# A change to a kernel

A Trainium2 kernel in raw Bass. Each change is traced through the code before it is run; then its result is given, and at the end why.

## The inputs

From the reference program:

~~~python
D_MODEL = 1024
BATCH = 1
SEQ = 512
DEPTH = 1
SB_HEADS = 8
SB_HEAD_DIM = 64
SB_WIDTH = SB_HEADS * SB_HEAD_DIM
Q_BLOCK = 128
CONV_GROUPS = 8
CONV_GROUP_DIM = 64
CONV_WIDTH = CONV_GROUPS * CONV_GROUP_DIM
CONV_KSIZE = 3
N_BRANCHES = 2
N_GROUPS = 4
EXPERTS_PER_GROUP = 8
N_EXPERTS = N_GROUPS * EXPERTS_PER_GROUP
TOP_K_IN_GROUP = 2
D_EXPERT = 256
NORM_EPS = 1e-6
IN_SIZES = (SB_WIDTH, SB_WIDTH, SB_WIDTH, CONV_WIDTH, CONV_WIDTH, CONV_WIDTH, D_MODEL, D_MODEL)
IN_PROJ_WIDTH = sum(IN_SIZES)
IN_SPLITS = tuple(int(s) for s in np.cumsum(IN_SIZES)[:-1])
GRID_W = 64
CTX_LEN = 256
EPS = 1e-6
N_HEADS = 8
N_KV_HEADS = 2
HEAD_DIM = 64
AXIS_ROPE_DIM = HEAD_DIM // 2
ROPE_THETA = 10000.0
HY_DIM = D_MODEL // 2
HY_ORDER = 2
HY_SHORT = 3
HY_EMB_BANDS = 16
HY_EMB_DIM = 1 + 2 * HY_EMB_BANDS
HY_FFN = 64
HY_FAST_DECAY = 0.3
HY_SLOW_DECAY = 1.5
HY_TARGET = 1e-2
Q_DIM = N_HEADS * HEAD_DIM
KV_DIM = N_KV_HEADS * HEAD_DIM
HY_COLS = (HY_ORDER + 1) * HY_DIM
def setup_inputs(seed=0):
    out = dict(first_inputs(seed))
    for name, value in second_inputs(seed + 1).items():
        if name != "x":
            out[name + "_2"] = value
    return out
def setup_inputs(seed=0):
    import zlib
    import numpy as np
    out = dict(_drawn_inputs(seed))
    spreads = {}
    factors = {'k_norm_g': 3.023,
     'b_router_group': 3.774,
     'b_router_expert': 2.779,
     'ctx_2': 3.385,
     'ada_b_2': 2.683,
     'norm_mix_g_2': 6.455,
     'norm_ffn_g_2': 28.336,
     'q_norm_g_2': 36.821,
     'k_norm_g_2': 38.227,
     'hy_conv_b_2': 6.514,
     'hf_b1_2': 7.449,
     'hf_b2_2': 6.213,
     'hf_b3_2': 4.853,
     'hf_freq_2': 8.0,
     'final_norm_g_2': 7.887}
    for name, (base, spread) in spreads.items():
        noise = np.random.default_rng([zlib.crc32(name.encode()), seed]).standard_normal(out[name].shape)
        drawn = base * np.exp(spread * noise) if base else spread * noise
        out[name] = __import__('jax').numpy.asarray(drawn.astype(out[name].dtype))
    for name, factor in factors.items():
        out[name] = (out[name] * factor).astype(out[name].dtype)
    return out
~~~

## The kernel

This version passes the check below. Parts that the changes do not touch are left out, as marked.

~~~python
import math
import numpy as np
import concourse.bass as bass
from concourse import mybir
S = 512
D = 1024
EPS = 1e-6
BIG = 1.0e30
PCOLS = {}
_n = 0
for _name, _w in [("g1", 8), ("gf1", 8), ("qg1", 1), ("kg1", 1), ("cw", 12), ("rb", 36), ("ab", 48),
                  ("g2", 8), ("gf2", 8), ("gfin", 8), ("qg2", 1), ("kg2", 1), ("hcw", 36), ("hcb", 12),
# ... lines 13 to 20 left out
    def wait_ge(self, sem, n):
        if n > self.had.get(id(sem), 0):
            self.had[id(sem)] = n
            self.eng.wait_ge(sem, n)
class Slots:
    def __init__(self, full, n):
        self.free, self.full_sem = list(range(n)), full
        self.count, self.let_go = [0] * n, [None] * n
        self.order, self.at = [], {}
    def take(self, key, n_dma=1):
        i = self.free.pop(0)
        self.count[i] += 16 * n_dma
        self.at[key] = (i, (self.full_sem[i], self.count[i]), self.let_go[i])
        self.order.append(key)
    def drop(self, key, sem, value):
        i = self.at[key][0]
# ... lines 37 to 51 left out
def program(nc, A, out):
# ... lines 53 to 59 left out
    MUL, ADD, SUB, MAX = ALU.mult, ALU.add, ALU.subtract, ALU.max
# ... lines 61 to 63 left out
    with ctx:
        v, a, t, g = nc.vector, nc.scalar, nc.tensor, nc.gpsimd
        def sb(name, cols, dt=f32, stack=None, side=None):
            return (stack or ctx).enter_context(nc.sbuf_tensor(name, [128, cols], dt, side=side))
        def sem(name):
            return ctx.enter_context(nc.semaphore(name))
        s = {n: sem("s_" + n) for n in (
            "const par tid z_v zd x0 x1 x2 x3 nsq nmm nv nw h_v pj_mm pj_a hn_v cv sc_a ada_v ada_mm ada_a att_mm att_a att_v "
            "mg_mm mg_v op_mm op_v wr rt_mm rt_v rt_a ht_mm ht_a hd mi_mm mi_a mi_v mu_mm mu_a mu_v mt_mm mm_v md_mm md_a md_v "
# ... lines 73 to 77 left out
            "w0 w1 w2 w3 w4 w5 ph_a ph_v").split()}
# ... lines 79 to 81 left out
        WL = [sb(f"Wr{i}", 4096, f32r, parts, "right")[:, :] for i in range(4)]
        parts.close()
        X = sb("X", 8 * S)[:, :].rearrange("p (k n) -> p k n", k=8)
        W = [sb(f"W{i}", 4096, f32, ring, "right")[:, :] for i in range(4)]
# ... lines 86 to 88 left out
        MODS = sb("mods", 136)
        TID = sb("tid", 4, u32)
        NX = sb("nx", 1, u32)
        parts = ExitStack()
        HP1 = sb("hr", 8 * S, f32r, parts)[:, :].rearrange("p (k n) -> p k n", k=8)
# ... lines 94 to 99 stand in the diff
        NA = 46
        arena = sb("arena", NA * S, f32, early)
        ft = [sb(f"ft{i}", S, f32, early)[:, :] for i in range(2)]
        bank = [ctx.enter_context(nc.psum_tensor(f"P{i}", [128, 512], f32))[:, :] for i in range(8)]
# ... lines 104 to 107 left out
        def reg(at, n):
            assert at + n <= NA
            return arena[:, at * S:(at + n) * S]
        def tiles(at, n):
            return reg(at, n).rearrange("p (k n) -> p k n", k=n)
# ... lines 113 to 115 left out
        def par(name, i=None):
            lo, hi = PCOLS[name]
            return PAR[:, lo:hi] if i is None else PAR[:, lo + i:lo + i + 1]
        ident, ones, blk, iota = cst("ident"), cst("ones"), cst("blk"), cst("iota")
        SQ, NM, NR, NW = [TMP[:, 0:S], TMP[:, S:2 * S]], TMP[:, 2 * S:3 * S], TMP[:, 3 * S:4 * S], TMP[:, 4 * S:5 * S]
        k8 = lambda ap: ap.rearrange("p (k n) -> p k n", k=8)
        k4 = lambda ap: ap.rearrange("p (k n) -> p k n", k=4)
        k2 = lambda ap: ap.rearrange("p (k n) -> p k n", k=2)
        Q, K, V, AT = tiles(0, 4), tiles(4, 4), tiles(8, 4), tiles(12, 4)
        CB, CC, CU = tiles(16, 4), tiles(20, 4), tiles(24, 4)
        GA, GB = tiles(28, 8), tiles(36, 8)
# ... lines 127 to 137 left out
        WR = k8(small(8 * 36))
# ... lines 139 to 159 left out
        XT = [k8(reg(22 + 2 * i, 2)) for i in range(2)]
# ... lines 161 to 163 left out
        W.append(reg(8, 8))
        W.append(HF)
        GYX = [reg(8 + 2 * i, 2) for i in range(4)]
        GY = [(GX[0], GX[1]), (GX[2], GYX[0]), (GYX[1], GYX[2]), (GYX[3], GX[1])]
        CX = HC = k8(reg(38, 4))
# ... lines 169 to 193 left out
        ORDER1 += [("mg", n) for n in range(16)]
        for n in range(12):
            at = ORDER1.index(("ada", n))
            ORDER1.insert(at + 2, ("sum", n))
# ... lines 198 to 205 left out
        for p in range(40):
            if 20 <= p < 24:
                pj_evac.append((s["cv"], 5 * (p - 20) + 1))
# ... lines 209 to 212 left out
        slots = Slots([s[f"w{i}"] for i in range(6)], 6)
        for i in (4, 5):
            slots.free.remove(i)
        PJ_W = ["q", "k", "v", "cb", "cc", "cu", "ga0", "ga1", "gb0", "gb1"]
# ... lines 217 to 221 left out
        for kind, i, *_ in ORDER1:
# ... lines 223 to 237 left out
            if kind == "mg" and i % 8 == 0:
                slots.take(("mg", i // 8))
            if kind == "mg" and i % 8 == 7:
                slots.drop(("mg", i // 8), s["mg_mm"], i + 1)
        for half in range(2):
            slots.take(("op", half))
            slots.drop(("op", half), s["op_mm"], 4 * half + 4)
        slots.free.append(5)
        slots.let_go[5] = (s["ht_mm"], 8)
        slots.free.append(4)
        slots.let_go[4] = (s["hd"], 64)
# ... lines 249 to 276 left out
            slots.drop(("g2", i), s["gt_mm"], 4 * i + 4)
        for i in range(2):
            slots.take(("m2", i))
            slots.drop(("m2", i), s["m2_mm"], 8 * i + 8)
        for i in range(2):
# ... lines 282 to 288 stand in the diff
        def pj_hi(u):
            return HIV if u in (4, 5) else HIG if u < 12 else k8(WL[3])
        def pj_half(u):
            i = slots.at[PJ_W[u // 2]][0]
            cols = slice(256 * (u % 2), 256 * (u % 2) + 256)
            return k8(W[i])[:, :, cols], pj_hi(u)[:, :, cols], k8(WL[i])[:, :, cols]
# ... lines 295 to 303 left out
        slot = {key: W[x[0]] for key, x in slots.at.items()}
        def layer_step(i):
# ... lines 306 to 308 left out
            return ("dma", 0) if n == 0 else ("ctx", 0) if n == 1 else (("mm", "v", "sin")[(n - 2) % 3], (n - 2) // 3) if n < 11 else ("dma", 1)
# ... lines 310 to 313 left out
        RAW = [sb(f"raw{i}", 2048, f32, None, "right")[:, :] for i in range(2)]
        YT = [RAW[q // 2][:, 1024 * (q % 2):1024 * (q % 2) + 1024] for q in range(4)]
        UG = [sb(f"ug{i}", 1024, f32, None, "right")[:, :] for i in range(4)]
        HS = k8(UG[0])
        early.close()
        PART = [[sb(f"part{i}{p}", 2048, f32r)[:, :] for p in range(2)] for i in range(2)]
# ... lines 320 to 328 left out
        def wreg(at, n):
            assert at + n <= 32
            return WA[:, at * S:(at + n) * S]
# ... lines 332 to 338 left out
        hk = lambda lo: SMALL[:, lo:lo + 128].rearrange("p (h k) -> p h k", h=8)
# ... lines 340 to 343 left out
        POS, PLO = (SMALL[:, lo:lo + 128].bitcast(u32).rearrange("p (h k) -> p h k", h=8) for lo in (896, 1152))
# ... lines 345 to 365 left out
        for kind, c, half in UNIT:
# ... lines 367 to 373 left out
        for kind, c, half in UNIT:
# ... lines 375 to 378 left out
        behind = {1: "ex", 4: "sm", 8: "tx", 12: "gt"}
# ... lines 380 to 392 left out
        for kind in behind.values():
# ... lines 394 to 419 left out
        def vector_program(eng):
            dve = Port(eng)
            def tt(out_, in0, in1, op):
                return v.tensor_tensor(out=out_, in0=in0, in1=in1, op=op)
# ... lines 424 to 443 left out
            def low_half(u):
                if u < 20:
                    raw, hi, lo = pj_half(u)
                    dve.wait_ge(s["ph_a"], hi_part(u))
                    tt(lo, raw, hi.bitcast(f32), SUB).then_inc(s["ph_v"], 1)
            for k in range(1, 8):
                dve.wait_ge(s["ph_a"], k + 1)
                if k >= 2:
                    dve.wait_ge(s["ph_v"], k - 1)
                tt(NW, NW if k >= 2 else SQ[0], SQ[k % 2], ADD).then_inc(s["ph_v" if k < 7 else "nsq"], 1)
# ... lines 454 to 458 left out
            for k in range(8):
                dve.wait_ge(s["ph_a"], 10 + k)
                tt(HP1[:, k, :], H[:, k, :], HP0[:, k, :].bitcast(f32), SUB).then_inc(s["ph_v"], 1)
# ... lines 462 to 470 left out
            def attention(h, ph):
                Z, E = ZB[h % 2], EB[h % 2]
                if ph == 0:
                    dve.wait_ge(s["att_a"], AA0[h, 0] + 7)
# ... lines 475 to 479 left out
                if ph == 1:
                    for i in range(4):
# ... lines 482 to 485 left out
                        dve.wait_ge(s["att_mm"], x + 1)
                        tt(z, z, b[:, 0:n], SUB).then_inc(s["att_v"], 1)
                        dve.wait_ge(s["att_v"], AV0[h, 1] + 2 * i + 1)
                        tt(z[:, 0:128], z[:, 0:128], cst("nmask"), ADD).then_inc(s["att_v"], 1)
            def conv(p):
                c = p - 20
                b, cu, y = bank[p % 2], CC[:, c, :], CU[:, c, :]
                dve.wait_ge(s["pj_mm"], p + 1)
                dve.wait_ge(*pj_evac[16 + c])
                tt(cu, cu, b, MUL).then_inc(s["cv"], 1)
                dve.wait_ge(s["cv"], 5 * c + 1)
                ts(y, cu, par("cw", 8 + c), None, MUL).then_inc(s["cv"], 1)
                dve.wait_ge(s["cv"], 5 * c + 2)
                stt(y[:, 1:S], cu[:, 0:S - 1], par("cw", 4 + c), y[:, 1:S], MUL, ADD).then_inc(s["cv"], 1)
                dve.wait_ge(s["cv"], 5 * c + 3)
                stt(y[:, 2:S], cu[:, 0:S - 2], par("cw", c), y[:, 2:S], MUL, ADD).then_inc(s["cv"], 1)
                dve.wait_ge(s["cv"], 5 * c + 4)
                tt(y, y, CB[:, c, :], MUL).then_inc(s["cv"], 1)
            def merge(n, ga, gb, mm, done, gates):
                gg, c = (ga if n < 8 else gb), n % 8
                dve.wait_ge(s[mm], n + 1)
                dve.wait_ge(*gates(n))
                tt(gg[:, c, :], gg[:, c, :], mg_bank[n % 4], MUL).then_inc(s[done], 1)
# ... lines 509 to 525 stand in the diff
            for w in range(2):
                stt(G2[:, 8 * w:8 * w + 8], MOD[:, 8:16, w], 1.0, par("g2"), ADD, MUL).then_inc(s["ada_v"], 1)
            stt(GF2, MOD[:, 32:40, 0], 1.0, par("gf2"), ADD, MUL).then_inc(s["ada_v"], 1)
            n_rt = [0]
            def rt(ins, name=None):
                n_rt[0] += 1
                ins.then_inc(s["rt_v"], 1)
                if name:
                    mark[name] = n_rt[0]
            def rt_wait():
# ... lines 536 to 549 stand in the diff
            rt(tt(LGT[0:36, :], bank[6][0:36, :], NR[0:36, :], MUL), "lgt")
            def scale_rows(lo, hi):
                for k in range(lo, hi):
                    stt(H[:, k, :], X[:, k, :], par("gf1", k), NR, MUL, MUL).then_inc(s["h_v"], 1)
            scale_rows(0, 2)
# ... lines 555 to 557 left out
            rt(tt(LG, k4(bank[6][:, 0:144]), par("rb").unsqueeze(1).broadcast_to([128, 4, 36]), ADD))
# ... lines 559 to 583 left out
            rt(tt(ND[:, :, 0:1], V8[:, :, 1:2], V8[:, :, 0:1], SUB), "nd")
# ... lines 585 to 599 left out
            rt(v.tensor_copy(RK, k4(bank[6][:, 0:128])))
# ... lines 601 to 613 left out
            rt(tt(CU2, CUM, OVF, SUB))
# ... lines 615 to 617 left out
            rt(stt(CU2, CU2, NP - 1.0, par("half"), ADD, SUB))
# ... lines 619 to 629 left out
            for n_, src in enumerate((SL, TL)):
# ... lines 631 to 665 left out
            def tile_in(i):
                dve.wait_ge(s["mi_mm"], 2 * i + 2)
                dve.wait_ge(s["mu_mm"], i - 1)
                v.tensor_copy(XT[i % 2][:, 4:8, :], k4(bank[1])).then_inc(s["mi_v"], 1)
# ... lines 670 to 673 left out
            def layers(step):
# ... lines 675 to 679 left out
                if kind == "v":
# ... lines 681 to 684 left out
                    at = 7 * li
# ... lines 686 to 688 left out
                    dve.wait_ge(s["ly_v"], at + 1)
                    ts(n_, u, 1.0 / (2.0 * math.pi), magic, MUL, ADD).then_inc(s["ly_v"], 1)
                    dve.wait_ge(s["ly_v"], at + 2)
                    ts(n_, n_, -magic, None, ADD).then_inc(s["ly_v"], 1)
                    for m, x in enumerate((c1, c2, c3)):
                        dve.wait_ge(s["ly_v"], at + 3 + m)
                        stt(u, n_, -x, u, MUL, ADD).then_inc(s["ly_v"], 1)
                    dve.wait_ge(s["ly_v"], at + 6)
# ... lines 697 to 715 left out
            with eng.If(more > 0):
                x = Port(eng, dve.had)
                for j in range(NX_):
                    x.wait_ge(s["xp"], 6 * j + 2)
                    v.tensor_copy(XT[0][:, 4:8, :], k4(bank[1])).then_inc(s["xv"], 1)
# ... lines 721 to 735 left out
            def combine(q):
# ... lines 737 to 742 left out
                for c in range(2):
                    xs = X[:, 4 * c:4 * c + 4, q * 128:(q + 1) * 128]
                    dve.wait_ge(s["cb_mm"], 2 * q + c + 1)
                    tt(xs, xs, k4(bank[(2, 6)[c]]), ADD).then_inc(s["cb_v"], 1)
# ... lines 747 to 773 left out
            def filters(kind, o, i=0):
                at = 25 * o
                if kind == "fc":
                    fw, bw = SB_[:, i, :], DB_[:, i, :]
                    dec = k4(slot["f2"][:, 2048:4096])
                    dve.wait_ge(*full["f2"])
                    dve.wait_ge(s["md_mm"], 2 * NP)
                    dve.wait_ge(s["fl_mm"], at + 2 * i + 1)
                    fl_inc(tt(fw, bank[4], dec[:, i, :], MUL), ("bf", o, i))
                    dve.wait_ge(s["fl_mm"], at + 2 * i + 2)
# ... lines 784 to 789 left out
                if kind == "fs":
                    dve.wait_ge(s["fl_mm"], at + 16)
# ... lines 792 to 834 left out
            def short(n, dst):
                c, raw = n % 4, SQ[n % 2]
                w = lambda j: par("hcw", j * 12 + n)
                dve.wait_ge(s["hp_a"], n + 1)
                ts(dst, raw, w(1), par("hcb", n), MUL, ADD).then_inc(s["hp_v"], 1)
                dve.wait_ge(s["hp_v"], 3 * n + 1)
                stt(dst[:, 1:S], raw[:, 0:S - 1], w(0), dst[:, 1:S], MUL, ADD).then_inc(s["hp_v"], 1)
                dve.wait_ge(s["hp_v"], 3 * n + 2)
                stt(dst[:, 0:S - 1], raw[:, 1:S], w(2), dst[:, 0:S - 1], MUL, ADD).then_inc(s["hp_v"], 1)
            def spectrum(o):
                for f in range(4):
# ... lines 846 to 859 left out
                    tt(yc, yc, p, SUB).then_inc(s["sp_v"], 1)
# ... lines 861 to 911 left out
            def low(n):
                if n < len(UNIT):
# ... lines 914 to 916 left out
                    hi, lo = PART[n % 2]
                    tt(lo, RAW[n % 2], hi.bitcast(f32), SUB).then_inc(s["un_lo"], 1)
            norm(18, 1.0 / D, S)
            n_h2 = 0
            for k in range(9):
# ... lines 922 to 926 left out
                if k:
                    dve.wait_ge(s["hr_a"], k)
                    stt(HR[1][:, k - 1, :], H2[:, k - 1, :], MOD[:, 23 + k, 0:1], HR[0][:, k - 1, :].bitcast(f32), ADD, SUB).then_inc(s["h2_v"], 1)
# ... lines 930 to 957 left out
            def best_pairs(q, n):
# ... lines 959 to 968 left out
                elif n < 16:
                    if n == 11:
                        at = 0
# ... lines 972 to 1073 left out
            def weights(x, n):
# ... lines 1075 to 1079 left out
                at = 1 + 5 * x
                if n == 0:
# ... lines 1082 to 1085 left out
                    dve.wait_ge(s["wg_v"], at)
# ... lines 1087 to 1089 left out
                else:
                    dve.wait_ge(s["wg_v"], at + 2)
                    for i, y in enumerate((oa, ob, oc)):
                        tt(two(y), two(O1), rows(GT[i]), MUL).then_inc(s["wg_v"], 1)
            def weighted(n):
# ... lines 1095 to 1098 left out
                for i in range(5):
# ... lines 1100 to 1102 left out
                    if i:
                        dve.wait_ge(s["ge_a"], 4 * n + i)
                        dve.wait_ge(s["gm_v"], 8 * n + GM[i - 1])
                        tt(GE[n % 2][1][:, i - 1, :], GIN[n % 2][:, i - 1, :], GE[n % 2][0][:, i - 1, :].bitcast(f32), SUB).then_inc(s["gm_v"], 1)
# ... lines 1107 to 1144 left out
        def scalar_program(eng):
            act = Port(eng)
            def squares(c, srcs, n, ready=None):
                for i, src in enumerate(srcs):
                    g_ = NOFF[c] + i
                    if ready:
                        act.wait_ge(*ready(i))
# ... lines 1152 to 1163 left out
            for k in range(8):
                act.wait_ge(s[f"x{k // 2}"], 16)
                if k >= 2:
                    act.wait_ge(s["ph_v"], max(1, k - 2))
                a.activation(SQ[k % 2], X[:, k, :], ACT.Square).then_inc(s["ph_a"], 1)
            root(0, S)
            def high_half(u):
                if u < 20:
                    raw, hi, lo = pj_half(u)
                    act.wait_ge(*full[PJ_W[u // 2]])
                    for x in pj_free(u):
                        act.wait_ge(*x)
                    a.activation(hi, raw, ACT.Copy).then_inc(s["ph_a"], 1)
            high_half(0)
            for k in range(8):
                act.wait_ge(s["h_v"], k + 1)
                a.activation(HP0[:, k, :], H[:, k, :], ACT.Copy).then_inc(s["ph_a"], 1)
            def project(p):
# ... lines 1182 to 1184 left out
                dst = ((Q, K, V, CB, CC)[p // 4] if p < 20 else GA if p < 32 else GB)[:, c if p < 20 else (p - 24) % 8, :]
                if p >= 32:
                    act.wait_ge(s["att_mm"], 72)
                a.activation(dst, b, ACT.Sigmoid if p >= 24 else ACT.Copy).then_inc(s["pj_a"], 1)
# ... lines 1189 to 1196 left out
            def attention(h, ph):
                j, po = h // 2, 64 * (h % 2)
                Z, E = ZB[h % 2], EB[h % 2]
                if ph == 0:
                    for i in range(4):
                        n = 512 - 128 * i
                        x = AX0[h, 0] + i
                        act.wait_ge(s["att_mm"], x + 1)
                        if h >= 2:
                            act.wait_ge(s["att_mm"], AX0[h - 2, 2] + 1)
                        a.activation(Z[:, OFF[i]:OFF[i] + n], bank[2 + x % 4][:, 0:n], ACT.Copy, scale=0.125).then_inc(s["att_a"], 1)
                    act.wait_ge(s["att_a"], AA0[h, 0] + 4)
                    a.activation(E, Z, ACT.Abs).then_inc(s["att_a"], 1)
                    act.wait_ge(s["att_a"], AA0[h, 0] + 5)
                    a.activation(E, E, ACT.Exp, scale=-1.0).then_inc(s["att_a"], 1)
                    act.wait_ge(s["att_a"], AA0[h, 0] + 6)
                    a.activation(E, E, ACT.Ln, bias=1.0).then_inc(s["att_a"], 1)
                if ph == 1:
                    act.wait_ge(s["att_v"], AV0[h, 1] + 8)
                    a.activation(Z, Z, ACT.Exp).then_inc(s["att_a"], 1)
                if ph == 2:
# ... lines 1218 to 1223 stand in the diff
                if kind == "att":
                    attention(*i)
# ... lines 1226 to 1243 stand in the diff
            for q in range(4):
                a.activation(EX[:, q, 0:4], L8[:, q, 0:4], ACT.Exp, bias=NM4[:, q, 0:1], accum_out=SM[:, q, 0:1]).then_inc(s["rt_a"], 1)
            act.wait_ge(s["rt_v"], mark["nd"])
            a.activation(ND[:, :, 1:2], ND[:, :, 0:1], ACT.Exp).then_inc(s["rt_a"], 1)
            for x in range(8):
                q, c = x % 4, x // 4
                act.wait_ge(s["ht_mm"], x + 1)
                a.activation(HT[:, q, c * 512:(c + 1) * 512], bank[2 + x % 4], ACT.Copy).then_inc(s["ht_a"], 1)
# ... lines 1252 to 1254 left out
            def tile_in(i):
                act.wait_ge(s["mi_mm"], 2 * i + 1)
                act.wait_ge(s["mu_mm"], i - 1)
                a.activation(XT[i % 2][:, 0:4, :], k4(bank[0]), ACT.Copy).then_inc(s["mi_a"], 1)
            def tile_up(i):
                act.wait_ge(s["mu_mm"], i + 1)
                act.wait_ge(s["mt_mm"], i - 1)
# ... lines 1262 to 1268 stand in the diff
                    a.dma_start(FW2[0:64, :], A["hf_w2"]).then_inc(s["lay"], 16)
                    a.dma_start(FW3[0:64, :], A["hf_w3"]).then_inc(s["lay"], 16)
                if kind == "ctx":
                    squares(10, [CX[:, k, :] for k in range(8)], 256, lambda i: (s["cx"], 16))
# ... lines 1273 to 1288 left out
            for i in range(NP):
# ... lines 1290 to 1293 left out
                a.activation(YS[i % 3][:, 0:512], bank[5], ACT.Copy).then_inc(s["md_a"], 1)
# ... lines 1295 to 1303 left out
            with eng.If(more > 0):
# ... lines 1305 to 1308 left out
                for j in range(NX_):
                    i = NP + j
                    x.wait_ge(s["xp"], 6 * j + 1)
                    a.activation(XT[0][:, 0:4, :], k4(bank[0]), ACT.Copy).then_inc(s["xa"], 1)
# ... lines 1313 to 1316 left out
                    a.activation(YS[0][:, 0:512], bank[5], ACT.Copy).then_inc(s["xa"], 1)
# ... lines 1318 to 1321 left out
            def keys(kind, i=0):
                if kind == "hx":
                    act.wait_ge(s["cb_v"], 16)
                    act.wait_ge(s["kv_mm"], 1)
                    a.activation(KK[:, 512:768], bank[0][:, 0:256], ACT.Copy).then_inc(s["kk_a"], 1)
                    act.wait_ge(s["kv_mm"], 2)
                    a.activation(VV[:, 4:6, :], bank[1][:, 0:256].rearrange("p (k n) -> p k n", n=128), ACT.Copy).then_inc(s["kk_a"], 1)
# ... lines 1329 to 1335 left out
                if kind == "k1":
                    act.wait_ge(s["kp_mm"], 1)
                    a.activation(KK[:, 0:512], bank[2], ACT.Copy).then_inc(s["kk_a"], 1)
                    squares(13, [KK[:, 0:512]], 512, lambda i: (s["kk_a"], 3))
                    root(13, 512)
                if kind == "v1":
                    act.wait_ge(s["kp_mm"], 2)
                    a.activation(VV[:, 0:4, :], bank[0].rearrange("p (k n) -> p k n", n=128), ACT.Copy).then_inc(s["kk_a"], 1)
                if kind == "qq" and 1 <= i < 5:
                    c = i - 1
                    act.wait_ge(s["kp_mm"], 3 + c)
                    a.activation(QQ[:, c, :], bank[(1, 2, 0, 1)[c]], ACT.Copy).then_inc(s["kk_a"], 1)
# ... lines 1348 to 1367 left out
            def raw_part(n):
                act.wait_ge(s["hp_mm"], n + 1)
                act.wait_ge(s["hp_v"], 3 * (n - 1))
                a.activation(SQ[n % 2], bank[n % 2], ACT.Copy).then_inc(s["hp_a"], 1)
            def to_tokens(n, dst):
                act.wait_ge(s["tt_mm"], n + 1)
                a.activation(dst[:, n % 4, :], bank[2 + n % 2], ACT.Copy).then_inc(s["tt_a"], 1)
# ... lines 1375 to 1390 left out
            for it in range(33):
# ... lines 1392 to 1400 left out
                if it:
# ... lines 1402 to 1406 left out
                    a.activation(PT[:, 0:4, q * 128:(q + 1) * 128], k4(bank[4]), ACT.Copy).then_inc(s["tr_a"], 1)
                    if q == 3:
                        act.wait_ge(s["pv_mm"], h + 1)
                        a.activation(A2[po:po + 64, j, :], bank[6][po:po + 64, :], ACT.Copy).then_inc(s["pv_a"], 1)
            def high(n):
# ... lines 1412 to 1416 left out
                a.activation(PART[n % 2][0], RAW[n % 2], ACT.Copy).then_inc(s["un_hi"], 1)
# ... lines 1418 to 1429 left out
            for i in range(8):
                if i:
                    high(i + 1)
                for j in range(2):
                    f = 2 * i + j
                    act.wait_ge(s["fx_mm"], f + 1)
                    a.activation(QP[:, f, :], bank[f % 2], ACT.Copy).then_inc(s["fx_a"], 1)
            for c in range(2):
                act.wait_ge(s["hs_mm"], c + 1)
                a.activation(HT0[:, 512 * c:512 * c + 512], bank[2 + c], ACT.Copy).then_inc(s["hs_a"], 1)
            def scores(q):
                for x in range(4):
# ... lines 1442 to 1444 left out
                    a.activation(SC1[:, 4 * x:4 * x + 4, :], bank[2 + x % 2].rearrange("p (i n) -> p i n", i=4), ACT.Copy).then_inc(s["sc2_a"], 1)
# ... lines 1446 to 1448 left out
            def columns(q):
                if q:
                    qs = slice(q * 128 - 128, q * 128)
                    act.wait_ge(s["tx_mm"], q + 1)
                    for dst, lo in ((I1T, 0), (I2T, 128)):
                        a.activation(dst[:, qs, :], bank[5][:, lo:lo + 128].unsqueeze(2).broadcast_to([128, 128, 2]), ACT.Copy).then_inc(s["tk_a"], 1)
            def weights(x, n):
# ... lines 1456 to 1458 left out
                for f in range(2):
# ... lines 1460 to 1463 left out
                    a.activation(wv[:, :, h0:h0 + 4].rearrange("p i t -> p t i"),
                                 bank[4 + f].rearrange("p (t i) -> p t i", t=4), ACT.Copy).then_inc(s["wg_a"], 1)
# ... lines 1466 to 1479 left out
            def first_parts(n):
# ... lines 1481 to 1485 left out
                for i in range(4):
                    act.wait_ge(s["gm_v"], 8 * n + GM[i])
                    act.wait_ge(s["vd_mm"], 6 * (n - 1))
                    a.activation(GE[n % 2][0][:, i, :], GIN[n % 2][:, i, :], ACT.Copy).then_inc(s["ge_a"], 1)
# ... lines 1490 to 1510 left out
            for half in range(2):
                for q in (0, 2):
# ... lines 1513 to 1518 left out
                    a.activation(YT[q][:, 512 * half:512 * half + 512], b, ACT.Copy).then_inc(s["hs_a"], 1)
            squares(19, [X[:, k, :] for k in range(8)], S, lambda i: (s["y2_v"], i + 1))
            root(19, S)
        def tensor_program(eng):
# ... lines 1523 to 1530 left out
            def project(p):
                b, wh, wl = bank[p % 2], pj_hi(p // 2), k8(WL[slots.at[PJ_W[p // 4]][0]])
# ... lines 1533 to 1535 left out
                pe.wait_ge(s["ph_v"], lo_part(5 if 8 <= p < 12 else p // 2))
                for k in range(8):
                    cols = slice(c * 128, (c + 1) * 128)
                    if 8 <= p < 12:
                        t.matmul(b, HP0[:, k, cols], wh[:, k, :], start=k == 0, stop=False)
                        t.matmul(b, HP0[:, k, cols], wl[:, k, :], start=False, stop=False)
                        ins = t.matmul(b, HP1[:, k, cols], wh[:, k, :], start=False, stop=k == 7)
                    else:
                        t.matmul(b, wh[:, k, cols], HP0[:, k, :], start=k == 0, stop=False)
                        t.matmul(b, wh[:, k, cols], HP1[:, k, :], start=False, stop=False)
                        ins = t.matmul(b, wl[:, k, cols], HP0[:, k, :], start=False, stop=k == 7)
# ... lines 1547 to 1551 left out
            wh, wl = pj_hi(0), k8(WL[slots.at["q"][0]])
            for x, (w, h) in enumerate(((wh, HP0), (wh, HP1), (wl, HP0))):
                for k in range(8):
                    if x == 0:
                        pe.wait_ge(s["ph_a"], 10 + k)
                    if x == 1:
                        pe.wait_ge(s["ph_v"], 7 + k)
                    if x == 2:
                        pe.wait_ge(s["ph_v"], lo_part(0))
# ... lines 1561 to 1568 left out
            def att_free(x):
                h, ph, i = att_x[x]
                return (s["att_v"], AV0[h, 1] + 2 * i + 1) if ph == 1 else (s["att_a"], AA0[h, ph] + i + 1)
            def attention(h, ph):
                j, po = h // 2, 64 * (h % 2)
                Z, E = ZB[h % 2], EB[h % 2]
                for i in range(4) if ph < 2 else range(1):
# ... lines 1576 to 1579 left out
                    if ph == 0:
                        pe.wait_ge(s["hn_v"], 5 + j)
                        t.matmul(b[:, 0:n], K[po:po + 64, j, i * 128:(i + 1) * 128], Q[po:po + 64, j, i * 128:512],
                                 start=True, stop=True).then_inc(s["att_mm"], 1)
                    if ph == 1:
# ... lines 1585 to 1589 left out
                        ins.then_inc(s["att_mm"], 1)
                    if ph == 2:
                        pe.wait_ge(s["att_a"], AA0[h, 1] + 1)
# ... lines 1593 to 1595 left out
                        ins.then_inc(s["att_mm"], 1)
            def modulation(n):
                if n < 12:
                    w = k8(slot["ada", n])
                    pe.wait_ge(*full["ada", n])
                    pe.wait_ge(s["sc_a"], 1)
                    pe.wait_ge(s["ada_a"], n)
                    for k in range(8):
                        lo = 32 * (k % 4)
                        ins = t.matmul(bank[6][lo:lo + 32, :], SCP[:, 32 * k:32 * k + 32], w[:, k, :], start=k < 4, stop=k >= 4)
                    ins.then_inc(s["ada_mm"], 1)
                if n:
# ... lines 1608 to 1610 left out
                    for c in range(4):
                        at = 8 * (n - 1) + 2 * c
                        ins = t.matmul(bank[7][:, at:at + 2], ADR[:, c * 128:(c + 1) * 128], SEL[:, 0:2], start=True, stop=True)
                    ins.then_inc(s["ada_mm"], 1)
            def merge(n, key, srcs, banks, mm):
                w = k4(slot[key, n // 8])
                pe.wait_ge(*full[key, n // 8])
                c = n % 8
                for k in range(4):
                    ins = t.matmul(banks[n % 4], w[:, k, c * 128:(c + 1) * 128], srcs[n // 8][:, k, :], start=k == 0, stop=k == 3)
                ins.then_inc(s[mm], 1)
            for kind, *i in ORDER1:
# ... lines 1623 to 1628 left out
                elif kind == "mg":
                    n = i[0]
                    pe.wait_ge(s["att_a"], 72)
                    if n >= 4:
# ... lines 1633 to 1640 stand in the diff
                    if n >= 2:
                        pe.wait_ge(s[evac], n - 1)
                    for k in range(8):
# ... lines 1644 to 1651 stand in the diff
                pe.wait_ge(s["op_v"], k + 1)
                ins = t.matmul(bank[6][0:36, :], WR[:, k, :], X[:, k, :], start=k == 0, stop=k == 7)
                if k == 7:
# ... lines 1655 to 1661 stand in the diff
            t.matmul(bank[7], ones, NW, start=True, stop=True).then_inc(s["nmm"], 1)
            pe.wait_ge(s["rt_v"], mark["lgt"])
            for q in range(4):
                ins = t.transpose(bank[6][:, q * 36:(q + 1) * 36], LGT[0:36, q * 128:(q + 1) * 128], ident[0:36, 0:36])
            ins.then_inc(s["rt_mm"], 1)
            pe.wait_ge(s["mg_v"], 23)
# ... lines 1668 to 1697 left out
            def tile_up(i):
# ... lines 1699 to 1701 left out
                for x in range(2):
                    pe.wait_ge(*full["up", 2 * i + x])
                for k in range(8):
                    for x in range(2):
                        xs, w = slice(64 * x, 64 * x + 64), k8(slot["up", 2 * i + x])
                        ins = t.matmul(bank[2 + i % 2][xs, :], XT[i % 2][:, k, xs], w[:, k, :], start=k == 0, stop=k == 7)
                ins.then_inc(s["mu_mm"], 1)
            def layers(kind, li):
                if kind == "ctx":
                    norm(10, ones, 256)
                if kind == "mm":
# ... lines 1713 to 1717 left out
            pe.wait_ge(s["op_v"], 8)
# ... lines 1719 to 1722 left out
            for i in range(NP):
# ... lines 1724 to 1728 left out
                pe.wait_ge(*full["down", i])
                pe.wait_ge(s["mm_v"], i + 1)
                for c in range(2):
                    pe.wait_ge(s["md_v" if c else "md_a"], i)
                    for k in range(2):
                        for x in range(2):
                            xs, w = slice(64 * x, 64 * x + 64), k2(slot["down", i][:, 2048 * x:2048 * x + 2048])
# ... lines 1736 to 1768 left out
            def keys(kind, i=0):
                w = slot["kv"][:, 0:2048].rearrange("p (k n) -> p k n", k=8)
                if kind == "kv":
                    pe.wait_ge(*full["kv"])
# ... lines 1773 to 1808 left out
                if kind == "qq":
                    if i < 4:
                        w = k8(slot["q2"])
                        pe.wait_ge(*full["q2"])
# ... lines 1813 to 1822 left out
            def filters(kind, o, i=0):
# ... lines 1824 to 1841 left out
                if kind == "ff":
                    FC, FS = k4(slot["f1"][:, 0:2048]), k4(slot["f1"][:, 2048:4096])
                    pe.wait_ge(*full["f1"])
# ... lines 1845 to 1864 left out
            def hy_part(n):
                w = k8(slot["hy", n // 4])
                pe.wait_ge(*full["hy", n // 4])
# ... lines 1868 to 1873 left out
            def to_tokens(n, src, ready):
                pe.wait_ge(s["hp_v"], ready)
# ... lines 1876 to 1923 left out
            def gate_half(n):
                c = n // 2
                w = k8(slot["g2", c // 4])
                if n % 2 == 0:
                    pe.wait_ge(*full["g2", c // 4])
# ... lines 1929 to 1972 left out
            def from_features(n, f, j, lo=0):
                wh, wl = (k8(x) for x in PART[n % 2])
# ... lines 1975 to 2055 left out
            for kind, n in V_STEPS:
# ... lines 2057 to 2061 left out
                for half in range(2):
                    unit = v_unit[n] + half
                    wh, wl = (k4(x) for x in PART[unit % 2])
# ... lines 2065 to 2144 left out
        def sync_program(eng):
            sp = Port(eng)
            def load(key, pieces):
# ... lines 2148 to 2150 left out
                for lo, hi, view, src in pieces:
                    nc.sync.dma_start(view(W[i][:, lo:hi]), src).then_inc(s[f"w{i}"], 16)
            def cols(w, lo, n=512):
# ... lines 2154 to 2225 left out
            def chunk(n):
# ... lines 2227 to 2231 left out
                nc.sync.dma_start(GIN[n % 2], k4(Ad[n])).then_inc(s[f"gin{n % 2}"], 16)
# ... lines 2233 to 2268 left out
def constants():
# ... lines 2270 to 2289 left out
    ar, ac = row[:, None] * inv, col[:, None] * inv
# ... lines 2291 to 2306 left out
def layout(I):
    c = np.ascontiguousarray
    def cols(x):
# ... lines 2310 to 2362 left out
~~~

## The check

Each version is built for the chip and then run in the instruction-level simulator with its race detector on. The run must end, and the outputs must be finite and agree with the reference within bounds. A version can fail by a data race, a semaphore race, a deadlock, NaN or inf, wrong values, a read of memory that it has not written, or a refusal by the build. The simulator fills memory that was never written with NaN and refuses most reads of bytes that still belong to an earlier tile. The race detector takes semaphore waits and drains, with what follows from them, as order. Queue order serves between TensorE's matmuls and transposes, except in the row-tile case below; on another engine it does not order a compute instruction's write after an earlier compute instruction's read, whatever the distance. It also counts as data races, when nothing orders them, two engines on one PSUM bank and 32-partition quadrant, reads included; two matmuls from different row tiles of one tiling mode into one bank and quadrant; and two Pool instructions in which different Q7 cores both read or both write the same 16 partitions, the cores being counted from each operand's start partition. A wait on an engine's compute instruction covers its earlier compute instructions. Most reads of SBUF or PSUM bytes last written under another tensor's name are refused, padding included.

## Change 1, to the kernel above

~~~diff
--- before.py
+++ after.py
@@ -94,6 +94,10 @@
         AR = sb("ar", 46 * S, f32r, parts)
         HIV = AR[:, 16 * S:24 * S].rearrange("p (k n) -> p k n", k=8)
         HIG = AR[:, 28 * S:36 * S].rearrange("p (k n) -> p k n", k=8)
+        ar = lambda at, n: AR[:, at * S:(at + n) * S].rearrange("p (k n) -> p k n", k=n)
+        BH, BL = (ar(8, 4), ar(4, 4)), (ar(12, 4), ar(24, 4))
+        GH, GL = ar(36, 8), ar(28, 8)
+        HIM = [AR[:, (16 + 4 * i) * S:(20 + 4 * i) * S] for i in range(2)]
         parts.close()
         HF = sb("H", 8 * S, f32, early)[:, :]
         H = HF.rearrange("p (k n) -> p k n", k=8)
@@ -282,7 +286,25 @@
             slots.take(("o2", i))
             slots.drop(("o2", i), s["o2_mm"], 4 * i + 4)
         full = {key: x[1] for key, x in slots.at.items()}
-        PA1, PV1 = 36, 34
+        seq_a = [("br", b, c) for b in (1, 0) for c in range(4)] + [("w", 0), ("w", 1)]
+        seq_v = list(seq_a)
+        AT_MERGE_A, AT_MERGE_V = {}, {}
+        for n in range(16):
+            AT_MERGE_A[n] = [("w", n // 4 + 1)] * (n in (4, 8, 12)) + [("ga", n - 9)] * (n > 8)
+            AT_MERGE_V[n] = [("w", n // 4 + 1)] * (n in (5, 9, 13)) + [("ga", n - 10)] * (n > 9)
+            seq_a += AT_MERGE_A[n]
+            seq_v += AT_MERGE_V[n]
+        seq_a += [("ga", 7), ("w", 5), ("sq", 0), ("sq", 1), ("w", 6), ("sq", 2), ("sq", 3), ("w", 7)] + [("sq", k) for k in range(4, 8)]
+        seq_v += [("ga", 6), ("ga", 7), ("w", 5), ("sq", 1), ("w", 6), ("sq", 2), ("sq", 3), ("w", 7)] + [("sq", k) for k in range(4, 7)]
+        HA = {x: 37 + i for i, x in enumerate(seq_a)}
+        HV = {x: 35 + i for i, x in enumerate(seq_v)}
+        def half_of(u):
+            key = ("mg", u // 2) if u < 4 else ("op", u // 2 - 2)
+            k, view = (4, k4) if u < 4 else (8, k8)
+            i, n = slots.at[key][0], 2048 // k
+            cols = slice(n * (u % 2), n * (u % 2) + n)
+            return key, view(W[i])[:, :, cols], view(HIM[u % 2]), view(WL[i])[:, :, cols]
+        half_free = lambda u: [("mg_mm", 4 * (u - 2) + 4)] if 2 <= u < 6 else [("op_mm", 2 * (u - 6) + 2)] if u >= 6 else [("cv", 20)]
         hi_part = lambda u: 9 if u == 0 else 17 + u
         lo_part = lambda u: 15 + u
         n_slot3 = slots.let_go_pj
@@ -509,17 +531,31 @@
                 if n >= 8:
                     dve.wait_ge(s[done], MGV[n])
                     tt(ga[:, c, :], ga[:, c, :], gg[:, c, :], ADD).then_inc(s[done], 1)
+            def low_part(x):
+                dve.wait_ge(s["ph_a"], HA[x])
+                if x[0] == "w":
+                    key, raw, hi, lo = half_of(x[1])
+                elif x[0] == "br":
+                    raw, hi, lo = (AT, CU)[x[1]][:, x[2], :], BH[x[1]][:, x[2], :], BL[x[1]][:, x[2], :]
+                else:
+                    raw, hi, lo = GA[:, x[1], :], GH[:, x[1], :], GL[:, x[1], :]
+                tt(lo, raw, hi.bitcast(f32), SUB).then_inc(s["ph_v"], 1)
             for kind, *i in ORDER1:
                 if kind == "att":
                     attention(*i)
                 elif kind == "mg":
                     mg_bank = bank[2:6]
                     merge(i[0], GA, GB, "mg_mm", "mg_v", lambda n: pj_evac[24 + n])
+                    for x in AT_MERGE_V[i[0]]:
+                        low_part(x)
                 elif kind == "pj":
                     if i[0] % 2 and i[0] > 13:
                         low_half(i[0] // 2 + 1)
                     if 20 <= i[0] < 24:
                         conv(*i)
+                    if i[0] >= 37:
+                        for x in seq_v[{37: slice(0, 4), 38: slice(4, 8), 39: slice(8, 10)}[i[0]]]:
+                            low_part(x)
             dve.wait_ge(s["ada_mm"], 24)
             tt(MOD, bank[7][:, 0:96].rearrange("p (k n) -> p k n", n=2), par("ab").unsqueeze(2).broadcast_to([128, 48, 2]), ADD).then_inc(s["ada_v"], 1)
             dve.wait_ge(s["ada_v"], 1)
@@ -536,14 +572,18 @@
                 dve.wait_ge(s["rt_v"], n_rt[0])
             dve.wait_ge(s["wr"], 16)
             rt(tt(WR, WR, par("gf1").unsqueeze(2).broadcast_to([128, 8, 36]), MUL), "wrg")
+            for x in (("ga", 6), ("ga", 7), ("w", 5)):
+                low_part(x)
             for c in range(8):
                 dve.wait_ge(s["op_mm"], c + 1)
                 dve.wait_ge(s[f"x{c // 2}"], 32)
                 tt(X[:, c, :], X[:, c, :], bank[c % 2], ADD).then_inc(s["op_v"], 1)
+                if c in (2, 4):
+                    low_part(("w", 5 + c // 2))
                 if c:
-                    dve.wait_ge(s["ph_a"], PA1 + c + 1)
+                    dve.wait_ge(s["ph_a"], HA["sq", c])
                     if c >= 2:
-                        dve.wait_ge(s["ph_v"], PV1 + c - 1)
+                        dve.wait_ge(s["ph_v"], HV["sq", c - 1])
                     tt(NW, NW if c >= 2 else SQ[0], SQ[c % 2], ADD).then_inc(s["ph_v" if c < 7 else "nsq"], 1)
             norm(9, 1.0 / D, S)
             dve.wait_ge(s["rt_mm"], 1)
@@ -1218,6 +1258,21 @@
                     x = AX0[h, 2]
                     act.wait_ge(s["att_mm"], x + 1)
                     a.activation(AT[po:po + 64, j, :], bank[2 + x % 4][po:po + 64, :], ACT.Copy).then_inc(s["att_a"], 1)
+            def high_part(x):
+                if x[0] == "w":
+                    key, raw, hi, lo = half_of(x[1])
+                    act.wait_ge(*full[key])
+                    for name, n in half_free(x[1]):
+                        act.wait_ge(s[name], n)
+                elif x[0] == "br":
+                    act.wait_ge(s["att_a"], 72)
+                    act.wait_ge(s["att_mm"], 72)
+                    act.wait_ge(s["cv"], 20)
+                    raw, hi = (AT, CU)[x[1]][:, x[2], :], BH[x[1]][:, x[2], :]
+                else:
+                    act.wait_ge(s["mg_v"], 8 + 2 * x[1] + 2)
+                    raw, hi = GA[:, x[1], :], GH[:, x[1], :]
+                a.activation(hi, raw, ACT.Copy).then_inc(s["ph_a"], 1)
             act.wait_ge(s["z_v"], 1)
             a.activation(SCP.rearrange("p (k n) -> p k n", n=32)[:, :, 0:2], par("cc").rearrange("p (k n) -> p k n", n=2), ACT.Silu).then_inc(s["sc_a"], 1)
             for kind, *i in ORDER1:
@@ -1226,18 +1281,28 @@
                 elif kind == "sum":
                     act.wait_ge(s["ada_mm"], 2 * i[0] + 1 if i[0] else 1)
                     a.activation(ADR, bank[6], ACT.Copy).then_inc(s["ada_a"], 1)
+                elif kind == "mg":
+                    for x in AT_MERGE_A[i[0]]:
+                        high_part(x)
                 elif kind == "pj":
                     if i[0] % 2 == 0 and i[0] > 12:
                         high_half(i[0] // 2 + 1)
                     if not 20 <= i[0] < 24:
                         project(*i)
+                    if 36 <= i[0] < 39:
+                        for x in seq_a[{36: slice(0, 4), 37: slice(4, 8), 38: slice(8, 10)}[i[0]]]:
+                            high_part(x)
             act.wait_ge(s["att_mm"], 72)
             a.dma_start(WR, A["w_router"].rearrange("(k p) n -> p k n", p=128)).then_inc(s["wr"], 16)
+            high_part(("ga", 7))
+            high_part(("w", 5))
             act.wait_ge(s["nmm"], NOFF[9])
             for k in range(8):
+                if k in (2, 4):
+                    high_part(("w", 5 + k // 2))
                 act.wait_ge(s["op_v"], k + 1)
                 if k >= 2:
-                    act.wait_ge(s["ph_v"], PV1 + max(1, k - 2))
+                    act.wait_ge(s["ph_v"], HV["sq", max(1, k - 2)])
                 a.activation(SQ[k % 2], X[:, k, :], ACT.Square).then_inc(s["ph_a"], 1)
             root(9, S)
             act.wait_ge(s["rt_v"], mark["nm"])
@@ -1262,7 +1327,7 @@
                 a.activation(SG[i % 2][:, 0:256], bank[2 + i % 2][:, 0:256], ACT.Silu).then_inc(s["mu_a"], 1)
             def layers(kind, li):
                 if kind == "dma" and li == 0:
-                    act.wait_ge(s["mg_v"], 24)
+                    act.wait_ge(s["op_mm"], 8)
                     a.dma_start(CX, A["ctx"].rearrange("(k p) n -> p k n", p=128)).then_inc(s["cx"], 16)
                     a.dma_start(ZF[0:33, :], A["zf"]).then_inc(s["lay"], 16)
                     a.dma_start(FW1[0:33, :], A["hf_w1"]).then_inc(s["lay"], 16)
@@ -1633,8 +1698,16 @@
                         pe.wait_ge(s["mg_v"], MGV[n - 4])
                     if n >= 8:
                         pe.wait_ge(s["cv"], 20)
-                    merge(n, "mg", (AT, CU), bank[2:6], "mg_mm")
-            def out_proj(key, M, ready, banks, evac, mm, behind=None):
+                    u, c = n // 4, n % 4
+                    key, raw, wh, wl = half_of(u)
+                    pe.wait_ge(s["ph_v"], max(HV["w", u], HV["br", n // 8, 3]))
+                    for k in range(4):
+                        cols = slice(c * 128, (c + 1) * 128)
+                        t.matmul(bank[2 + n % 4], wh[:, k, cols], BH[n // 8][:, k, :], start=k == 0, stop=False)
+                        t.matmul(bank[2 + n % 4], wh[:, k, cols], BL[n // 8][:, k, :], start=False, stop=False)
+                        ins = t.matmul(bank[2 + n % 4], wl[:, k, cols], BH[n // 8][:, k, :], start=False, stop=k == 3)
+                    ins.then_inc(s["mg_mm"], 1)
+            def out_proj(key, M, ready, banks, evac, mm):
                 for n in range(8):
                     w = k8(slot[key, n // 4])
                     pe.wait_ge(*full[key, n // 4])
@@ -1644,8 +1717,6 @@
                         pe.wait_ge(s[ready], 8 + 2 * k + 2)
                         ins = t.matmul(banks[n % 2], w[:, k, (n % 4) * 128:(n % 4) * 128 + 128], M[:, k, :], start=k == 0, stop=k == 7)
                     ins.then_inc(s[mm], 1)
-                    if behind and n:
-                        behind(n - 1)
             def route(k):
                 pe.wait_ge(s["ada_a"], 12)
                 pe.wait_ge(s["rt_v"], mark["wrg"])
@@ -1655,7 +1726,20 @@
                     ins.then_inc(s["rt_mm"], 1)
             pe.wait_ge(*pj_evac[38])
             pe.wait_ge(*pj_evac[39])
-            out_proj("op", GA, "mg_v", bank[0:2], "op_v", "op_mm", route)
+            for n in range(8):
+                u, cols = 4 + n // 2, slice((n % 2) * 128, (n % 2) * 128 + 128)
+                key, raw, wh, wl = half_of(u)
+                if n >= 2:
+                    pe.wait_ge(s["op_v"], n - 1)
+                pe.wait_ge(s["ph_v"], HV["w", u])
+                for k in range(8):
+                    pe.wait_ge(s["ph_v"], HV["ga", k])
+                    t.matmul(bank[n % 2], wh[:, k, cols], GH[:, k, :], start=k == 0, stop=False)
+                    t.matmul(bank[n % 2], wh[:, k, cols], GL[:, k, :], start=False, stop=False)
+                    ins = t.matmul(bank[n % 2], wl[:, k, cols], GH[:, k, :], start=False, stop=k == 7)
+                ins.then_inc(s["op_mm"], 1)
+                if n:
+                    route(n - 1)
             route(7)
             pe.wait_ge(s["nsq"], NOFF[9] + 1)
             pe.wait_ge(s["ada_v"], 1)
~~~

### Trace

1. Hunks in order.
- Views: BH, BL, GH, GL and HIM over the f32r tensor `ar`.
- Schedules: `seq_a`, `seq_v`, HA, HV, `half_of`, `half_free` replace PA1 and PV1.
- Vector: `low_part` runs in the merges, at pj 37 to 39, and around the `op_v` loop, counting `ph_v`.
- Scalar: `high_part` runs at pj 36 to 38, in the merges and around the squares, counting `ph_a`.
- The CX load wait moves from `mg_v` 24 to `op_mm` 8.
- Tensor: merge and output projection become three matmuls per k, in banks 2–5 and 0–1; `behind` becomes an inline `route`.

2. Is `ar` at the arena's addresses? Parts hold `hr` (8·S) then `ar` (46·S). After `parts.close()`, `H` (8·S) then `arena` (46·S) take the same places, so tile numbers match. No new allocation is made.

3. Which tiles do the branch parts take? `BH, BL = (ar(8, 4), ar(4, 4)), (ar(12, 4), ar(24, 4))` gives BH = (tiles 8–11, 4–7) and BL = (12–15, 24–27). A first suspicion is that BH[1] lies on AT. It does not: BH[0] is V, BH[1] is K, BL[0] is AT in place and BL[1] is CU in place. GH is GB (36–43), GL is GA in place, and HIM is CB and CC (16–23).

4. Are V and K dead when written? The branch form waits `att_a` 72, `att_mm` 72 and `cv` 20. Score matmuls (K) and the last attention phase are then complete. Scalar's earlier squares of K precede them through the norm, `hn_v` and `att_mm` chain. CB and CC are last read by conv, whose 20th increment is `cv` 20; `half_free` gives that for u = 0, 1.

5. In-place lows: Vector waits `ph_a` HA[x], so the Scalar read of the raw bytes is over. Vector reads raw under its old name and rewrites the same bytes as `ar` or `Wr`. CU was written by Vector itself; Scalar's `cv` 20 followed by Vector's `ph_a` wait orders that. The AT writes are covered by Scalar's `att_a` 72 and that same `ph_a` wait.

6. `ph_a` count: 8 squares, `high_half(0)` makes 9, 8 for H makes 17, and u = 1..19 end at 36 (`17 + u`). `high_half(19)` is at p = 36, ahead of the new block, so base 37 holds. `ph_v`: `15 + 19` = 34, and `low_half(19)` at p = 37 is ahead of the new block, so base 35 holds.

7. Emission against lists, Scalar: p = 36 branch 1, p = 37 branch 0, p = 38 w0, w1. Then n = 4 w2, n = 8 w3, n = 9 ga0, n = 12 w4 and ga3, n = 15 ga6. After that come ga7, w5, sq0, sq1, w6, sq2, sq3, w7, sq4..7. The loop puts w6 before k = 2 and w7 before k = 4, as listed.
Vector: n = 5 w2, n = 9 w3, n = 10 ga0, n = 13 w4 and ga3, n = 15 ga5. Then ga6, ga7, w5, sq1, w6, sq2, sq3, w7, sq4, sq5, sq6; sq7 goes to `nsq`. At c = 2 the low part precedes the sum, matching the list.

8. Weight halves: mg is [4, 1024], halves of 512, u = n//4, columns (n%4)·128. op is [8, 512], halves of 256, u = 4 + n//2, columns (n%2)·128. HIM's 2048 columns fit both. Slots 4 and 5 are removed from the free list here, so WL[0..3] suffices. WL[i] is allocated on the right where W[i] later lies, with equal sizes, so the low is in place and the other half keeps its W name. Slots drop at `mg_mm` and `op_mm` values that follow every reader.

9. HIM reuse: u = 2 waits `mg_mm` 4 (u0 served n = 0..3), u = 3 8, u = 4 12, u = 5 16, u = 6 `op_mm` 2 (u4 served n = 0, 1), u = 7 `op_mm` 4. All are exact.

10. GH: `mg_v` ≥ 8 + 2k + 2. Merges 0..7 give 8 and each later one 2, so merge 8 + k ends at exactly that number, when GB[k] has been read and GA[k] is final. k = 0: 10; k = 7: 24.

11. Can the three engines lock in the merges? Scalar n = 4 needs `mg_mm` 4, which uses w0 only. Vector n = 5 stops for w2; PE n = 6, 7 need only `mg_v` of merges 2, 3. PE n = 8 needs w2. Scalar n = 8 needs `mg_mm` 8; Vector takes w3 after merge 9, whose matmul uses w2. PE n = 12 then has w3. Scalar n = 12 needs `mg_mm` 12, and PE n = 11 needs merge 7; no cycle. Scalar n = 15 (ga6) needs `mg_v` 22, merge 14, before Vector's ga5 at n = 15. ga7 needs 24 and comes after.

12. Output projection: PE n = 0 waits w4 and ga0..7. Vector does ga6, ga7 after `wr` 16, whose DMA Scalar issues before ga7. PE n = 1, `route(0)` needs `op_v` 1 and the rt mark, both earlier on Vector. n = 2 needs w5. Scalar w6 needs `op_mm` 2, and its sq1 needs `op_v` 2. Vector c = 2 needs `op_mm` 3 (w5), then w6. PE n = 4 needs w6; Scalar w7 needs `op_mm` 4; Vector c = 4 needs `op_mm` 5 (w6), then w7; PE n = 6 follows. No cycle.

13. Projection tail: Scalar stops at p = 38 for the mg 0 load. If that slot is released by `pj_mm` 40, PE p = 39 needs the evacuation of 37 (done) and `lo_part(19)` (first at 37 on Vector), not Scalar's p = 39. An `ada` item between 38 and 39 could change this; the ORDER1 lines are left out.

14. Squares: k = 2 and 3 wait sq1, k = 4 waits sq2, so each SQ buffer has been read before it is rewritten.

15. PSUM: merge banks keep the `att_a` 72 and MGV waits, op banks the evacuation waits and `op_v` n−1. Each bank holds one group, started at k = 0 and stopped by the third matmul of the last k. By the Trainium skill's PSUM page the start clears only that bank, and `route` accumulates in bank 6. Both operands are f32r in SBUF, written by Scalar or Vector.

16. Later tenants: CX (38–41) would overwrite GH, and its wait is now `op_mm` 8. The FW loads follow the same wait. XT (22–25) over HIM is filled after `mi_mm`, which PE raises after the projection. Slot 4 (8–15) waits `hd` 64, slot 5 `ht_mm` 8. WR's place is left out; if it lay in K or HIM it would clash, and no printed line shows that.

17. Weighing: counts, regions and waits all match. The riskiest access is GH over GB with CX behind it, closed by `act.wait_ge(s["op_mm"], 8)`. Residual risk lies in the unseen small-buffer layout and ORDER1. The forecast is that the version passes.

Verdict before the run: it passes the check (chance of passing: 83 in 100).

### Result

The version passed the check. It also gave the right result on a Trainium2 chip.

## Why change 1 passed

A near version read memory that it had not written, or went out of bounds:

~~~text
RuntimeError: Attempt to read data for sbuf tensor Wr1 (id: 8) accessed memory that's potentially conflicting with
  - W1 (line 67, 
~~~

From that version to this one:

~~~diff
--- before.py
+++ after.py
@@ -550,11 +550,11 @@
                         low_part(x)
                 elif kind == "pj":
-                    if i[0] in (35, 37, 39):
-                        for x in seq_v[{35: slice(0, 4), 37: slice(4, 8), 39: slice(8, 10)}[i[0]]]:
-                            low_part(x)
                     if i[0] % 2 and i[0] > 13:
                         low_half(i[0] // 2 + 1)
                     if 20 <= i[0] < 24:
                         conv(*i)
+                    if i[0] >= 37:
+                        for x in seq_v[{37: slice(0, 4), 38: slice(4, 8), 39: slice(8, 10)}[i[0]]]:
+                            low_part(x)
             dve.wait_ge(s["ada_mm"], 24)
             tt(MOD, bank[7][:, 0:96].rearrange("p (k n) -> p k n", n=2), par("ab").unsqueeze(2).broadcast_to([128, 48, 2]), ADD).then_inc(s["ada_v"], 1)
@@ -1290,6 +1290,6 @@
                     if not 20 <= i[0] < 24:
                         project(*i)
-                    if i[0] in (34, 36, 38):
-                        for x in seq_a[{34: slice(0, 4), 36: slice(4, 8), 38: slice(8, 10)}[i[0]]]:
+                    if 36 <= i[0] < 39:
+                        for x in seq_a[{36: slice(0, 4), 37: slice(4, 8), 38: slice(8, 10)}[i[0]]]:
                             high_part(x)
             act.wait_ge(s["att_mm"], 72)
~~~

The weak point is the two shared counters. `hi_part` is `17 + u` and `lo_part` is `15 + u`, so `high_half(19)` must be the 36th `ph_a` increment and `low_half(19)` the 34th `ph_v` increment. The new bases, `37 + i` and `35 + i`, need every new part to come later. Scalar issues `high_half(19)` at p = 36 ahead of its block `if 36 <= i[0] < 39`. Vector issues `low_half(19)` at p = 37 ahead of `if i[0] >= 37`.

The near version placed Scalar's branch parts at 34 and Vector's at 35, before `low_half(18)`. By then `low_half(17)` had brought `ph_v` to 32. The four branch lows could raise it to 36, so the projection's wait on `lo_part`, 33 for u = 18 and 34 for u = 19, no longer meant that those low halves existed. TensorE could then read a `Wr` half whose bytes were still the raw weights loaded as `W`. The message shows this: a read of `Wr1` meets bytes of `W1`. That the reader is a matmul on the low half of `gb1` is likely; the message does not name it. The deciding rule is the message's, a read under a name that did not last write the bytes; the counts come from the code.

The trace in hindsight. The forecast was right. Step 6 decided it: it counted `ph_a` to 36 and `ph_v` to 34 and found both last projection halves ahead of the new blocks, which is exactly where the near version differs. Step 13 rested on left-out slot and `ORDER1` lines, and step 16 left the place of `WR` open. The pass settles both doubts for the simulator, and the separate chip run also gave the right result. Step 17 named `GH` under `CX` as the riskiest access, but the near version failed at the counter order of step 6.

To carry over. When new increments join a semaphore whose waits are fixed counts, check on each engine that every old increment with a lower number is issued before the first new one. Otherwise an old wait can be met by a new instruction and its reader finds unwritten bytes.
